# A change to a kernel

A Trainium2 kernel in Tile. Each change is traced through the code before it is run; then its result is given, and at the end why.

## The inputs

From the reference program:

~~~python
D_MODEL = 2048
BATCH = 1
SEQ = 256
DEPTH = 1
N_HEADS_A = 16
D_LAT = 256
D_HEAD_A = 128
D_ATTN = N_HEADS_A * D_HEAD_A
N_HEADS_IDX = 16
D_IDX = 64
TOPK_MAX = 256
Q_BLOCK = 128
D_RNN = 2048
N_BLK_RNN = 16
D_BLK_RNN = D_RNN // N_BLK_RNN
CONV_W = 4
LRU_C = 8.0
N_BUCKETS = 32
MAX_DIST = 128
ALPHA = (2 * DEPTH) ** 0.25
BETA = (8 * DEPTH) ** -0.25
LN_EPS = 1e-5
IN_SIZES = (N_HEADS_A * D_LAT, D_LAT, D_ATTN, N_HEADS_IDX * D_IDX, D_IDX, N_HEADS_IDX,
            D_RNN, D_RNN, D_MODEL, D_MODEL)
D_IN = sum(IN_SIZES)
SPLIT_POINTS = tuple(int(v) for v in np.cumsum(IN_SIZES)[:-1])
kernel_name = "hybrid_dsa_rglru_gated_deepnorm"
_drawn_inputs = setup_inputs
def setup_inputs(seed: int = 0) -> dict:
    key = jax.random.key(seed)
    ks = jax.random.split(key, 18)
    f32 = jnp.float32
    nrm = lambda k, shape, s: jax.random.normal(k, shape, f32) * s
    u = jax.random.uniform(ks[9], (DEPTH, D_RNN), f32, 0.9, 0.999)
    p = u ** (1.0 / LRU_C)
    lru_lambda = jnp.log(p) - jnp.log1p(-p)
    return {
        "x": jax.random.normal(ks[0], (BATCH, SEQ, D_MODEL), f32),
        "w_in": nrm(ks[1], (DEPTH, D_MODEL, D_IN), D_MODEL ** -0.5),
        "kv_norm_g": 1.0 + nrm(ks[2], (DEPTH, D_LAT), 0.02),
        "w_uv": nrm(ks[3], (DEPTH, N_HEADS_A, D_LAT, D_HEAD_A), D_LAT ** -0.5),
        "w_branch_a": nrm(ks[4], (DEPTH, D_ATTN, D_MODEL), BETA * D_ATTN ** -0.5),
        "conv_w": nrm(ks[5], (DEPTH, CONV_W, D_RNN), CONV_W ** -0.5),
        "conv_b": nrm(ks[6], (DEPTH, D_RNN), 0.02),
        "w_gate_a": nrm(ks[7], (DEPTH, N_BLK_RNN, D_BLK_RNN, D_BLK_RNN), D_BLK_RNN ** -0.5),
        "b_gate_a": nrm(ks[8], (DEPTH, D_RNN), 0.02),
        "w_gate_x": nrm(ks[10], (DEPTH, N_BLK_RNN, D_BLK_RNN, D_BLK_RNN), D_BLK_RNN ** -0.5),
        "b_gate_x": nrm(ks[11], (DEPTH, D_RNN), 0.02),
        "lru_lambda": lru_lambda,
        "w_branch_b": nrm(ks[12], (DEPTH, D_RNN, D_MODEL), BETA * D_RNN ** -0.5),
        "rel_bias": nrm(ks[13], (N_BUCKETS, N_HEADS_A), 0.5),
        "w_out": nrm(ks[14], (DEPTH, D_MODEL, D_MODEL), BETA * D_MODEL ** -0.5),
        "ln_g": 1.0 + nrm(ks[15], (DEPTH, D_MODEL), 0.02),
        "ln_b": nrm(ks[16], (DEPTH, D_MODEL), 0.02),
    }
def setup_inputs(seed=0):
    import zlib
    import numpy as np
    out = dict(_drawn_inputs(seed))
    spreads = {}
    factors = {'kv_norm_g': 8.0,
     'conv_b': 59.504,
     'w_gate_a': 32.112,
     'b_gate_a': 64.0,
     'b_gate_x': 64.0,
     'lru_lambda': 29.464,
     'rel_bias': 6.067,
     'ln_g': 7.535,
     'ln_b': 7.967,
     'w_gate_x': 8.0}
    for name, (base, spread) in spreads.items():
        noise = np.random.default_rng([zlib.crc32(name.encode()), seed]).standard_normal(out[name].shape)
        drawn = base * np.exp(spread * noise) if base else spread * noise
        out[name] = __import__('jax').numpy.asarray(drawn.astype(out[name].dtype))
    for name, factor in factors.items():
        out[name] = (out[name] * factor).astype(out[name].dtype)
    return out
~~~

## The kernel

This version passes the check below. Parts that the changes do not touch are left out, as marked.

~~~python
import math
from contextlib import ExitStack
import numpy as np
import concourse.bass as bass
import concourse.tile as tile
from concourse import mybir
from concourse._compat import with_exitstack
from concourse.masks import make_identity
F32 = mybir.dt.float32
F32R = mybir.dt.float32r
AF = mybir.ActivationFunctionType
OP = mybir.AluOpType
PSUM = bass.MemoryType.PSUM
DRAM = bass.MemoryType.DRAM
P = 128
T = 256
DM = 2048
KT = DM // P
# ... lines 19 to 27 left out
O_Q = 0
O_C = O_Q + NH * DL
O_AG = O_C + DL
O_QI = O_AG + DM
O_KI = O_QI + NI * DI
O_WI = O_KI + DI
O_XR = O_WI + NI
O_RG = O_XR + DM
O_GA = O_RG + DM
O_GB = O_GA + DM
A_K = DL + NI
A_Q = A_K + DI
NA = A_Q + 4 * P
VL = 512
HG = 4
SLAB = HG * VL
CHUNKS = ("ga", "ba", "gb", "bb")
def col_jobs():
# ... lines 46 to 60 stand in the diff
def layer(ctx, tc, ar, out):
    nc = tc.nc
    jobs = col_jobs()
    at, end = {}, 0
    for job in jobs:
        at[job] = end
        end += ticks(job)
    def pool(name, side=None, **kw):
        return tc.tile_pool(name=name, bufs=1, side=side, **kw)
    const = ctx.enter_context(pool("const"))
    wpool = ctx.enter_context(pool("wpool"))
    big = ctx.enter_context(pool("big"))
    ev = ctx.enter_context(pool("ev"))
    psum = ctx.enter_context(tc.tile_pool(name="psum", bufs=1, space=PSUM))
    dram = ctx.enter_context(tc.tile_pool(name="dram", bufs=1, space=DRAM))
    ctx.enter_context(tc.manual_schedule())
    def f(ap):
        return ap.bitcast(F32)
    def hi_of(hi, src):
# ... lines 80 to 95 stand in the diff
    def tick(t):
        for gen in agenda.pop(t, []):
            try:
                wait = next(gen)
            except StopIteration:
                continue
            spawn(t + (wait or 1), gen)
    zero = const.tile([P, P], mybir.dt.bfloat16, name="zero")
    nc.vector.memset(zero, 0.0)
    one = const.tile([P, 1], F32, name="one")
    nc.vector.memset(one, 1.0)
    nc.scalar.activation(one, one, AF.Copy)
    eps = const.tile([P, 1], F32, name="eps")
    nc.vector.memset(eps, EPS)
    ident = const.tile([P, P], F32, name="ident")
    make_identity(nc, ident)
    params = const.tile([P, 8, 16], F32, name="params")
    causal = const.tile([P, 2, T], F32, name="causal")
    mask = const.tile([P, 2, T], F32, name="mask")
    kvg = const.tile([P, DL], F32, name="kvg")
    relb = const.tile([P, P], F32, name="relb")
    c8 = const.tile([P, 16], F32, name="c8")
    nc8 = const.tile([P, 16], F32, name="nc8")
    xs = big.tile([P, KT, 2 * T], F32R, name="xs")
    dv = dram.tile([NH, VL], F32, name="dv")
    dz = [dram.tile([P, HG, VL], F32, name=f"dz{g}") for g in range(NH // HG)]
    tiles = [job for job in jobs if job[0] not in CHUNKS]
    halves, where = [], {}
    for job in jobs:
        if job[0] == "q" and job[1] % 8 == 6:
            where["uv", job[1] // 8] = len(halves)
            halves.append(("wuv", job[1] // 8, 0))
        for pc in range(8 if job[0] in CHUNKS else 2):
            step = seven(job) and (seven(job)[0], seven(job)[1][pc])
            if step and step[1] is not None:
                where[step] = len(halves)
# ... lines 132 to 137 stand in the diff
    st = {"load": 0, "split": 0}
    def load_to(n):
        while st["load"] < min(n, len(halves)):
            i = st["load"]
            kind, a, s = halves[i]
            st["load"] += 1
            if kind in ("s1b", "s2b"):
                continue
# ... lines 146 to 169 stand in the diff
            if NO + 24 <= i < NO + 28:
# ... lines 171 to 177 stand in the diff
                    pieces.append((hi, lo))
                parts[i] = pieces
            else:
                if kind == "s1b":
# ... lines 182 to 187 stand in the diff
                    raw = raws[i] if kind == "s1a" else raws.pop(i)
                    src = [(slice(0, 1024), raw)]
                if kind == "s2a":
                    nc.vector.tensor_sub(form[k], form[k], raw[:, :512])
                hi = wpool.tile([P, 1024], F32R, name=f"hi{i}", tag="hi", bufs=5)
                lo = wpool.tile([P, 1024], F32R, name=f"lo{i}", tag="lo", bufs=5)
                for c, v in src:
                    hi_of(hi[:, c], v)
                for c, v in src:
                    lo_of(lo[:, c], v, hi[:, c])
                parts[i] = (hi, lo)
            st["split"] += 1
# ... lines 200 to 202 left out
    def mm6(o, pairs):
        n = len(pairs)
        for i, ((sh, sl), (mh, ml)) in enumerate(pairs):
            nc.tensor.matmul(o, sh, mh, start=i == 0, stop=False)
            nc.tensor.matmul(o, sh, ml, start=False, stop=False)
            nc.tensor.matmul(o, sl, mh, start=False, stop=i == n - 1)
# ... lines 209 to 215 left out
    with pool("pha", side="right") as pha:
# ... lines 217 to 228 left out
        def split_a(k):
# ... lines 230 to 233 left out
            lo = pha.tile([P, NA], F32R, name=f"alo{k}", tag="alo", bufs=3)
# ... lines 235 to 244 left out
        for k in range(KT):
# ... lines 246 to 253 left out
            hi, lo = sp.pop(k)
# ... lines 255 to 266 left out
            last = k == KT - 1
# ... lines 268 to 283 left out
        nc.scalar.activation(z, ssq, AF.Sqrt, scale=scale, bias=eps)
# ... lines 285 to 293 left out
    gt = ctx.enter_context(pool("gt"))
# ... lines 295 to 298 left out
    cT = {}
# ... lines 300 to 304 left out
    def post_a():
        kd = idx.tile([P, 2, 2, DI], F32, name="kd")
        pa = [idx.tile([P, A_Q], F32, name=f"pa{t}") for t in range(2)]
        ssq = idx.tile([P, 2], F32, name="ssq")
        tmp = idx.tile([P, 3, 2], F32, name="rt")
        nc.scalar.activation(pa[0], psc[0][:, :A_Q], AF.Copy)
        nc.vector.tensor_copy(pa[1], psc[1][:, :A_Q])
        yield
        for t in range(2):
            for e in range(2):
                nc.gpsimd.tensor_copy(kd[:, t, e, :], pa[t][:, A_K:A_Q])
            nc.scalar.activation(wi[:, t, :], pa[t][:, DL:A_K], AF.Copy, scale=DI ** -0.5 * NI ** -0.5)
# ... lines 317 to 321 left out
        ks[0] = slot("ks")
        hi_of(ks[0][:, :T], psk[:, :T])
        for t in range(2):
            junk = tmp_tile(f"junk{t}", "s")
            nc.scalar.activation(junk, pa[t][:, :DL], AF.Square, accum_out=ssq[:, t:t + 1])
        yield
        lo_of(ks[0][:, T:], psk[:, :T], ks[0][:, :T])
        yield 48
        rstd = yield from rsqrt(ssq, [tmp[:, i, :] for i in range(3)], 1.0 / DL)
        yield
        for t in range(2):
            nc.vector.scalar_tensor_tensor(cn[t], pa[t][:, :DL], rstd[:, t:t + 1], kvg, op0=OP.mult, op1=OP.mult)
        yield 9
        ps = aux_tile("pscT").rearrange("p (d s) -> p d s", d=2)
        for d in range(2):
            for t in range(2):
# ... lines 338 to 344 stand in the diff
            lo_of(cT[d][:, T:], ps[:, d, :], cT[d][:, :T])
    def post_qi(i, ps):
        s = yield from evac(ps, f"qi{i}")
        yield
        q = qis[i] = slot(f"qis{i}")
        heads = [(slice(0, DI), slice(DI, P), slice(0, T)), (slice(DI, P), slice(0, DI), slice(T, 2 * T))]
        for own, other, c in heads:
            hi_of(q[own, c], s[own, :])
        yield
        for own, other, c in heads:
            lo_of(q[other, c], s[own, :], q[own, c])
    def scores(i):
        q, k = qis[i], ks[0].rearrange("p (a s) -> p a s", a=2)
        pss = [aux_tile(f"pss{i}_{g}") for g in range(2)]
# ... lines 359 to 364 left out
        for g in range(2):
            rl.append(idx.tile([P, 2 * T], F32, name=f"rl{i}_{g}", tag="rl", bufs=4))
            nc.scalar.activation(rl[g][:, P:T], pss[g][:, P:T], AF.Copy)
# ... lines 368 to 372 left out
        for g in range(2):
            nc.gpsimd.tensor_scalar(rl[g][:, :P], rl[g][:, :P], 0.0, None, op0=OP.max)
# ... lines 375 to 421 left out
    bias = {}
    def load_bias(h):
        b = att.tile([P, 2, T], F32, name=f"bias{h}", tag="bias", bufs=2)
# ... lines 425 to 430 left out
        bias[h] = b
    vs = {}
    def values(g):
# ... lines 434 to 436 left out
        hi, lo = parts.pop(i)
# ... lines 438 to 443 left out
        def post():
            hi = att.tile([P, 2, 4 * P], F32R, name=f"vh{g}", tag="vh", bufs=2)
            lo = att.tile([P, 2, 4 * P], F32R, name=f"vl{g}", tag="vl", bufs=2)
# ... lines 447 to 453 left out
    qs = {}
    def post_q(i, ps):
# ... lines 456 to 458 left out
        if d == 0:
            qs[h] = att.tile([P, 2, 2 * T], F32R, name=f"qs{h}", tag="qs", bufs=2)
        hi_of(qs[h][:, d, :T], s)
        yield
        lo_of(qs[h][:, d, T:], s, qs[h][:, d, :T])
    us = {}
    def head(h):
        q = qs.pop(h)
        ps = aux_tile(f"psl{h}").rearrange("p (r s) -> p r s", r=2)
        mm6(ps[:, 0, :], [((q[:, d, P:T], q[:, d, T + P:]), (cT[d][:, :T], cT[d][:, T:])) for d in range(2)])
        for d in range(2):
            c = cT[d].rearrange("p (a s) -> p a s", a=2)[:, :, :P]
# ... lines 471 to 473 left out
        bm = bias.pop(h)
        lg = att.tile([P, T + P], F32, name=f"lg{h}", tag="lg", bufs=2)
        lr = (lg[:, :T], lg[:, T:])
        sm = att.tile([P, 8], F32, name=f"sm{h}", tag="sm", bufs=2)
        nc.scalar.activation(lr[1], ps[:, 1, P:], AF.Copy)
        yield
        nc.vector.tensor_add(bm[:, 1, :P], bm[:, 1, :P], lr[1])
        for r in range(2):
            nc.vector.tensor_tensor_reduce(out=lr[r], in0=ps[:, r, :W[r]], in1=bm[:, r, :W[r]], op0=OP.add,
                                           op1=OP.max, scale=1.0, scalar=TAKEN, accum_out=sm[:, r:r + 1])
        yield
        nc.vector.tensor_scalar(sm[:, 2:4], sm[:, 0:2], -DL ** -0.5, None, op0=OP.mult)
        yield
        for r in range(2):
            nc.scalar.activation(lr[r], lr[r], AF.Exp, scale=DL ** -0.5, bias=sm[:, 2 + r:3 + r],
                                 accum_out=sm[:, 4 + r:5 + r])
        yield
# ... lines 491 to 497 stand in the diff
        for s in range(2):
            nc.tensor.transpose(ps[:, (1 + s) * P:(2 + s) * P], lr[0][:, s * P:(s + 1) * P], ident)
        yield
        p0 = att.tile([P, 2 * T], F32R, name=f"pa{h}", tag="pa", bufs=2)
        p1 = att.tile([P, 2, P], F32R, name=f"pb{h}", tag="pb", bufs=2)
        hi_of(p0[:, :T], ps[:, :T])
        hi_of(p1[:, 0, :], ps[:, T:T + P])
        yield
        lo_of(p0[:, T:], ps[:, :T], p0[:, :T])
        lo_of(p1[:, 1, :], ps[:, T:T + P], p1[:, 0, :])
        yield 5
        g, e = divmod(h, 4)
        hi, lo = vs[g]
        c = slice(e * P, (e + 1) * P)
        ps = aux_tile(f"pspv{h}")
        late = ps.rearrange("p (a t) -> p a t", a=2)[:, :, P:]
        nc.tensor.matmul(ps, hi[:, 0, c], p0, start=True, stop=False)
        nc.tensor.matmul(late, hi[:, 1, c], p1, start=False, stop=False)
        nc.tensor.matmul(late, lo[:, 1, c], p1, start=False, stop=False)
        nc.tensor.matmul(ps[:, :T], lo[:, 0, c], p0[:, :T], start=False, stop=True)
        yield
        s = yield from evac(ps, f"pv{h}")
        yield
# ... lines 521 to 527 stand in the diff
    gates = {}
    def post_ag(i, ps):
        g = gate_tile(f"ag{i}") if i % 2 == 0 else gates["ag", i - 1]
        gates["ag", i] = g
        c = slice(i % 2 * T, (i % 2 + 1) * T)
        s = yield from evac(ps, f"ag{i}")
        yield
        nc.scalar.activation(g[:, c], s, AF.Sigmoid)
        yield
        nc.gpsimd.tensor_mul(g[:, c], g[:, c], s)
    def post_ga(i, pss):
        for t in range(2):
            g = gates["ga", i, t] = gate_tile(f"ga{i}_{t}")
            nc.scalar.activation(g, pss[t], AF.Sigmoid)
# ... lines 542 to 548 stand in the diff
        for t in range(2):
            g = gates["ga", i, t]
            nc.vector.tensor_mul(g, g, pss[t])
            yield
    def gate_bb(i):
        for t in range(2):
            g = gates["gb", i, t]
            nc.scalar.activation(g, g, AF.Sigmoid)
            yield 2
    def post_bb(i, pss):
        gs = [gates.pop(("gb", i, t)) for t in range(2)]
        for t in range(2):
            nc.vector.tensor_mul(gs[t], gs[t], pss[t])
            nc.vector.tensor_add(gs[t], gs[t], gates.pop(("ga", i, t)))
            yield
        yield 1 if i == 3 else 5
        for e in range(2):
            ps = aux_tile(f"psm{i}_{e}").rearrange("p (d s) -> p d s", d=2)
            for d in range(2):
                for t in range(2):
                    c = slice((2 * e + d) * P, (2 * e + d + 1) * P)
                    nc.tensor.transpose(ps[:, d, t * P:(t + 1) * P], gs[t][:, c], ident)
            yield
            d = slice(4 * i + 2 * e, 4 * i + 2 * e + 2)
            hi_of(xs[:, d, :T], ps)
            lo_of(xs[:, d, T:], ps, xs[:, d, :T])
    def lru_consts():
        lam = params[:, 7, :]
        t = const.tile([P, 4, 16], F32, name="lru")
        m, e, z, q = (t[:, i, :] for i in range(4))
        nc.vector.tensor_scalar(m, lam, -1.0, None, op0=OP.mult)
# ... lines 580 to 606 left out
    ri = {}
    def load_wg(q):
        raw = rp.tile([P, 4, 2 * P], F32, name=f"wgr{q}", tag="wgr", bufs=1)
        nc.sync.dma_start(raw, ar["wg"][q])
        yield 7 if q == 0 else 14
        hi = rp.tile([P, 4, 2 * P], F32R, name=f"wgh{q}", tag="wgh", bufs=2)
        lo = rp.tile([P, 4, 2 * P], F32R, name=f"wgl{q}", tag="wgl", bufs=2)
        hi_of(hi, raw)
        yield
        lo_of(lo, raw, hi)
        wgs[q] = (hi, lo)
    def post_xr(n, ps):
        xp = rp.tile([P, T + 3], F32, name=f"xp{n}", tag="xp", bufs=2)
# ... lines 620 to 622 left out
        xc = rp.tile([P, T], F32, name=f"xc{n}", tag="xc", bufs=4)
        nc.vector.tensor_scalar(xc, xp[:, 0:T], params[:, 0, n:n + 1], params[:, 4, n:n + 1],
                                op0=OP.mult, op1=OP.add)
        for k in range(1, 4):
            yield
            nc.vector.scalar_tensor_tensor(xc, xp[:, k:k + T], params[:, k, n:n + 1], xc,
                                           op0=OP.mult, op1=OP.add)
        yield
        xcs = rp.tile([P, 2 * T], F32R, name=f"xcs{n}", tag="xcs", bufs=3)
        hi_of(xcs[:, :T], xc)
        yield
        lo_of(xcs[:, T:], xc, xcs[:, :T])
        yield 3 if n == 15 else 5 if n % 2 else 6
        hi, lo = wgs[n // 4]
        ps = aux_tile(f"psg{n}")
        for g in range(2):
# ... lines 639 to 645 stand in the diff
        nc.vector.tensor_mul(t[:, T:], t[:, T:], xc)
    def decay(n):
        r, w = ri[n][:, :T], v[:, n, :]
        nc.scalar.activation(w, r, AF.Tanh, scale=c8[:, n:n + 1])
# ... lines 650 to 656 stand in the diff
        w = v[:, 4 * q:4 * q + 4, :]
        nc.scalar.activation(w, w, AF.Sqrt)
        yield
        nc.vector.memset(w[:, :, 0:1], 1.0)
        for n in range(4 * q, 4 * q + 4):
            yield
            nc.gpsimd.tensor_mul(v[:, n, :], v[:, n, :], ri[n][:, T:])
    def post_rg(n, ps):
        s = yield from evac(ps, f"rg{n}")
        yield
        g = tmp_tile(f"g{n}", "g", 2)
        nc.scalar.activation(g, s, AF.Sigmoid)
        h = ri[n][:, T:]
        nc.vector.tensor_tensor_scan(h, ri[n][:, :T], v[:, n, :], 0.0, op0=OP.mult, op1=OP.add)
        yield
        nc.vector.tensor_mul(g, g, s)
        yield
# ... lines 674 to 680 stand in the diff
    def load_fin():
        for e in range(2):
            nc.gpsimd.dma_start(y[e], ar["xres"][e * P:(e + 1) * P, :])
            yield 14
        for e, k in enumerate(("lng", "lnb")):
# ... lines 686 to 709 stand in the diff
            nc.vector.tensor_sub(v[1], v[0], a11)
            nc.vector.tensor_sub(v[3], a12, v[1])
            yield
            for i in range(4):
                hi_of(dst[i][:, :, 0, :], v[i])
            yield 2
            for i in range(4):
# ... lines 717 to 722 stand in the diff
        split_to(i + 5)
        load_to(i + 9)
        def a(row, t):
            return xs[:, row, t * P:(t + 1) * P], xs[:, row, T + t * P:T + (t + 1) * P]
        todo = {"s1": ((1, a(k, 0), i, 0), (5, S[1, k], i, 1), (6, S[2, k], i + 1, 0), (7, S[3, k], i + 1, 1)),
                "s2": ((2, a(8 + k, 0), i, 0), (3, S[4, k], i, 1), (4, a(8 + k, 1), i + 1, 0))}[phase]
        if k == 0:
            for p, *_ in todo:
                ps7[p] = aux_tile(f"ps7_{p}")
        for p, (mh, ml), n, e in todo:
            hi, lo = (v[:, e * 512:(e + 1) * 512] for v in parts[n])
            nc.tensor.matmul(ps7[p], mh, hi, start=k == 0, stop=False)
            nc.tensor.matmul(ps7[p], mh, lo, start=False, stop=False)
            nc.tensor.matmul(ps7[p], ml, hi, start=False, stop=k == 7)
            if e == 1:
                split_to(i + 6)
                load_to(i + 10)
        for n in (i, i + 1):
            parts.pop(n)
# ... lines 742 to 771 stand in the diff
    spawn(25, rel())
    spawn(D0 + 20, lru_consts())
    for i in range(8):
        spawn(12 + 8 * (i // 2) + 2 * (i % 2), scores(i))
    spawn(13 + 4 * 7 + 6, top_keys())
    for h in range(NH):
        spawn(D0 + 8 * h + 9, load_bias(h))
        spawn(D0 + 8 * h + 20, head(h))
# ... lines 780 to 788 stand in the diff
    def products(o, w, i, d, xd, t, first=True):
        hi, lo = w[i] if isinstance(w, list) else (p[:, i * 512:(i + 1) * 512] for p in w)
        mh = xd[:, t * P:(t + 1) * P]
        ml = xd[:, T + t * P:T + (t + 1) * P]
        nc.tensor.matmul(o, mh, hi, start=first and d == 0, stop=False)
        nc.tensor.matmul(o, mh, lo, start=False, stop=False)
        nc.tensor.matmul(o, ml, hi, start=False, stop=d == KT - 1)
    def seams(t):
        nonlocal att_stack, att, rnn_stack, rp, dec_stack, v, fin, y, gb
        if t == D0:
            idx_stack.close()
            att_stack = ExitStack()
            att = att_stack.enter_context(pool("att", side="right"))
# ... lines 802 to 805 left out
        if t == G0 + 14:
            rnn_stack.close()
            dec_stack = ExitStack()
            v = dec_stack.enter_context(pool("dec", side="right")).tile([P, 16, T], F32, name="decay")
        if t == FIN:
            dec_stack.close()
            fin = ctx.enter_context(pool("fin", side="right"))
            y = [fin.tile([P, DM], F32, name=f"y{e}") for e in range(2)]
            gb = [fin.tile([P, DM], F32, name=f"gb{e}") for e in range(2)]
            spawn(t, load_fin())
    att_stack = att = rnn_stack = rp = dec_stack = v = fin = y = gb = None
    def chunk(kind, i):
        rhs = us if kind in ("ba", "bb") else {k: xs[:, k, :] for k in range(KT)}
        pss = [acc_tile(f"ps_{kind}{i}_{t}") for t in range(2)]
        phase, steps = seven((kind, i)) or (None, (None,) * 8)
        for qt in range(16):
            t, n = at[kind, i] + qt, where[(kind, i), qt // 2]
            seams(t)
            if qt % 2 == 0 and steps[qt // 2] is not None:
                seven_step(phase, steps[qt // 2])
                if steps[qt // 2] == 7:
                    spawn(t, after_s1() if phase == "s1" else after_s2())
            for e in range(2):
                products(pss[e], parts[n], qt % 2, qt, rhs[qt], e)
            if qt % 2:
                parts.pop(n)
            tick(t)
            if qt % 2 == 0:
                split_to(n + 5)
                load_to(n + 9)
        spawn(t + 1, posts[kind](i, pss))
    def pair(kind, i):
        t0 = at[kind, i]
        if kind == "q" and i % 8 == 6:
            spawn(t0, values(i // 8))
        pss = [acc_tile(f"ps_{kind}{i + e}") for e in range(2)]
        for qt in range(8):
            t = t0 + qt
            seams(t)
            high, e, half = qt < 4, qt // 2 % 2, qt % 2
            n0 = where[(kind, i), 0]
            n = n0 + 2 * e + half
            w = parts[n][0 if high else 1]
            for kk in range(8):
                mm(pss[e], w[:, kk * P:(kk + 1) * P], xs[:, half * 8 + kk, :], high, high and half + kk == 0,
                   not high and half == 1 and kk == 7)
            if not high:
                parts.pop(n)
            tick(t)
            split_to(n + 5 if not high else n0 + 5)
# ... lines 856 to 861 stand in the diff
        elif i % 2 == 0:
            pair(kind, i)
    st6 = [fin.tile([P, 4, 6], F32, name=f"st{t}") for t in range(2)]
    mv = [fin.tile([P, 2], F32, name=f"mv{t}") for t in range(2)]
    tmp = [fin.tile([P, 4], F32, name=f"lt{t}") for t in range(2)]
    def residual(t, c, e, ps, done=False):
        to = ps if done else y[t][:, c]
        if not done:
            nc.vector.scalar_tensor_tensor(to, y[t][:, c], ALPHA, ps, op0=OP.mult, op1=OP.add)
        nc.vector.bn_stats(st6[t][:, e, :], to)
        rows.append((t, c, to))
    eye = const.tile([P, P], F32R, name="eye")
# ... lines 874 to 882 stand in the diff
        v = y[1][:, 3 * 512:]
        hi_of(eye, ident)
        nc.scalar.activation(ay[0], v, AF.Copy, scale=ALPHA)
        yield
        nc.vector.scalar_tensor_tensor(ay[1], v, ALPHA, f(ay[0]), op0=OP.mult, op1=OP.subtract)
        for ec in range(3):
            yield 2
            g = gb[0][:, ec * 512:(ec + 1) * 512]
            hi_of(ng[ec], g)
            yield
            q = slice(32, 64)
            lo_of(ng[ec][q], g[q], ng[ec][q])
    def out_post(ec, pss):
        c = slice(ec * 512, (ec + 1) * 512)
        for t in range(2):
            residual(t, c, ec, pss[t])
            yield
        v = y[1][:, c]
        nc.vector.tensor_mul(v, v, gb[0][:, c])
        yield
        hi_of(yg[ec][0], v)
        yield
        lo_of(yg[ec][1], v, yg[ec][0])
    rows = []
    def normalise(t):
# ... lines 908 to 910 left out
        for c, v in [(c, v) for u, c, v in rows if u == t]:
            if c.start == 512:
                theirs.append((slice(512, 768), v[:, :256]))
# ... lines 914 to 950 left out
        for ec in order:
# ... lines 952 to 963 left out
        for ec in order:
# ... lines 965 to 980 left out
    t0 = end
    spawn(t0 + 32, scaled_rows())
    for ec in range(3):
# ... lines 984 to 996 left out
    for t in range(2):
# ... lines 998 to 1001 left out
        for n in range(NO + 24, NO + 32):
# ... lines 1003 to 1006 left out
            t0 += 1
            split_to(len(halves))
        residual(t, slice(3 * 512, 4 * 512), 3, ps, done=t == 1)
# ... lines 1010 to 1014 left out
def t5_bucket(dist):
    n = np.maximum(dist, 0)
    nf = np.maximum(n, 1).astype(np.float32)
    large = 16 + (np.log(nf / np.float32(16)) / np.float32(math.log(8.0)) * np.float32(16)).astype(np.int32)
    return np.where(n < 16, n, np.minimum(large, 31))
def lay_out(x, w_in, kv_norm_g, w_uv, w_branch_a, conv_w, conv_b, w_gate_a, b_gate_a,
            w_gate_x, b_gate_x, lru_lambda, w_branch_b, rel_bias, w_out, ln_g, ln_b):
    w = w_in[0]
    ar = {}
    ar["xT"] = x[0].T.reshape(KT, P, T)
    ar["xres"] = x[0]
    ar["wA"] = np.concatenate([w[:, O_C:O_C + DL], w[:, O_WI:O_WI + NI], w[:, O_KI:O_KI + DI],
                               w[:, O_QI:O_QI + 4 * P]], axis=1).reshape(KT, P, NA)
    src = {"qi": O_QI, "ag": O_AG, "q": O_Q, "xr": O_XR, "rg": O_RG}
    tiles = [job for job in col_jobs() if job[0] not in CHUNKS]
    wt = np.empty((len(tiles), P, KT, P), np.float32)
    for j, (kind, i) in enumerate(tiles):
        o = src[kind] + i * P
        wt[j] = w[:, o:o + P].reshape(KT, P, P).transpose(1, 0, 2)
    ar["wt"] = wt
    for kind, m in (("ga", w[:, O_GA:O_GA + DM]), ("gb", w[:, O_GB:O_GB + DM]),
                    ("ba", w_branch_a[0]), ("bb", w_branch_b[0]), ("o", w_out[0])):
# ... lines 1037 to 1042 stand in the diff
    ar["params"] = np.stack([c.reshape(16, P).T for c in cols], axis=1)
    ar["kvg"], ar["lng"], ar["lnb"] = kv_norm_g[:1], ln_g[:1], ln_b[:1]
    ar["relb"] = np.pad(rel_bias, ((0, P - 32), (0, P - NH)))
    t = np.arange(T)
    ar["causal"] = np.where(t[None, :] <= t[:, None], np.float32(0), np.float32(NEG)).reshape(2, P, T).transpose(1, 0, 2)
    ar["onehot"] = (np.arange(P)[:, None] == t5_bucket(T - 1 - np.arange(VL))[None, :]).astype(np.float32)
    return {k: np.ascontiguousarray(v) for k, v in ar.items()}
def kernel(**inputs):
    import concourse.bacc as _bacc
    from concourse.bass_utils import run_bass_kernel_spmd as _run
    arrays = lay_out(**{k: np.asarray(v) for k, v in inputs.items()})
    nc = _bacc.Bacc("TRN2", target_bir_lowering=False, num_devices=1)
    aps = {k: nc.dram_tensor(f"in_{k}", a.shape, mybir.dt.from_np(a.dtype), kind="ExternalInput").ap()
           for k, a in arrays.items()}
    out = nc.dram_tensor("out_0", (T, DM), F32, kind="ExternalOutput").ap()
# ... lines 1058 to 1060 left out
    return r.results[0]["out_0"].reshape(1, T, DM)
~~~

## The check

Each version is built for the chip and then run in the instruction-level simulator with its race detector on. The run must end, and the outputs must be finite and agree with the reference within bounds. A version can fail by a data race, a semaphore race, a deadlock, NaN or inf, wrong values, a read of memory that it has not written, or a refusal by the build. The simulator fills memory that was never written with NaN and refuses most reads of bytes that still belong to an earlier tile. Tile gives a tile its slot at its first write; tiles of one tag take their slots in the order in which the code first writes them, while other ready work may be reordered; a deadlock over slots is found when the kernel is built.

## Change 1, to the kernel above

~~~diff
--- before.py
+++ after.py
@@ -46,15 +46,20 @@
     jobs = [("qi", i) for i in range(4, 8)]
     jobs += [("ag", i) for i in range(16)]
     jobs += [("q", i) for i in range(2 * NH)]
-    jobs += [("ga", i) for i in range(3)] + [("ba", i) for i in range(4)]
+    jobs += [("ga", i) for i in range(2)] + [("ba", i) for i in range(4)]
     jobs += [("xr", i) for i in range(16)]
-    jobs += [("gb", i) for i in range(1, 4)] + [("rg", i) for i in range(16)]
+    jobs += [("gb", i) for i in range(1, 3)] + [("rg", i) for i in range(16)]
     jobs += [("bb", i) for i in range(4)]
     return jobs
 def seven(job):
     return {("ba", 1): ("s1", (0, None, 1, None, 2, None, 3, None)),
             ("ba", 2): ("s1", (4, None, 5, None, 6, None, 7, None)),
             ("ba", 3): ("s2", tuple(range(8)))}.get(job)
+def quarters(pair):
+    steps = [("j1", k) for k in range(8)] + [("j2", k) for k in range(8)]
+    steps += [("j3", k) for k in range(4)] + [("j4", k) for k in range(8)]
+    n = (0, 0, 0, 2, 2, 2, 2, 3, 2, 2, 1, 2, 2, 3, 2, 3)
+    return steps[sum(n[:pair]):sum(n[:pair + 1])]
 def ticks(job):
     return 16 if job[0] in CHUNKS else 4
 @with_exitstack
@@ -80,16 +85,22 @@
         nc.scalar.activation(hi, src, AF.Copy)
     def lo_of(lo, src, hi):
         nc.vector.tensor_sub(lo, src, f(hi))
+    accs, auxs = [0, 1, 2, 3], [4, 5, 6, 7]
+    def bank(n, name):
+        return psum.tile([P, 512], F32, name=name, tag=f"bank{n}", bufs=1)
     def acc_tile(name):
-        return psum.tile([P, 512], F32, name=name, tag="acc", bufs=4)
+        accs.append(accs.pop(0))
+        return bank(accs[-1], name)
     def aux_tile(name):
-        return psum.tile([P, 512], F32, name=name, tag="aux", bufs=4)
-    def slot(name, dt=F32R):
-        return big.tile([P, 2 * T], dt, name=name, tag="slot", bufs=16)
+        auxs.append(auxs.pop(0))
+        return bank(auxs[-1], name)
+    def slot(name, dt=F32R, late=False):
+        tag, bufs = ("late", 2) if late else ("slot", 14)
+        return big.tile([P, 2 * T], dt, name=name, tag=tag, bufs=bufs)
     def tmp_tile(name, tag, bufs=3):
         return ev.tile([P, T], F32, name=name, tag=tag, bufs=bufs)
-    def gate_tile(name):
-        return gt.tile([P, 2 * T], F32, name=name, tag="gate", bufs=16)
+    def gate_tile(name, tag="gate"):
+        return gt.tile([P, 2 * T], F32, name=name, tag=tag, bufs=8)
     agenda = {}
     def spawn(t, gen):
         agenda.setdefault(t, []).append(gen)
@@ -132,6 +143,10 @@
                 halves += [(step[0] + e, step[1], 0) for e in "ab"]
             where[job, pc] = len(halves)
             halves.append(("w" + job[0], job[1], pc) if job[0] in CHUNKS else ("wt", tiles.index(job), pc))
+        if job[0] == "q" and job[1] % 2:
+            for step in quarters(job[1] // 2):
+                where[step] = len(halves)
+                halves.append((*step, 0))
     NO = len(halves)
     halves += [("wo", ec, pc) for ec in range(4) for pc in range(8)]
     raws, parts = {}, {}
@@ -146,24 +161,44 @@
             if kind == "s1a":
                 nc.sync.dma_start(form[a], ar["wgb"][0, 4 + a // 2, :, a % 2, :])
             raw = wpool.tile([P, 1024], F32, name=f"raw{i}", tag="raw", bufs=4)
+            raws[i] = raw
+            if kind in ("j2", "j4"):
+                src = ar["wgb"][3] if kind == "j2" else ar["wga"][2]
+                nc.sync.dma_start(raw[:, :512], src[4 + a // 2, :, a % 2, :])
+                continue
             if kind == "wt":
                 src = ar["wt"][a, :, s * 8:(s + 1) * 8, :].rearrange("p k c -> p (k c)")
+            elif kind == "j1":
+                src = ar["wj"][a].rearrange("p k c -> p (k c)")
+            elif kind == "j3":
+                src = ar["wga"][2, a].rearrange("p k c -> p (k c)")
             elif kind in ("s1a", "s2a"):
                 src = ar["ws"][a + (8 if kind == "s2a" else 0)].rearrange("p k c -> p (k c)")
             else:
                 src = ar[kind][a, s].rearrange("p k c -> p (k c)")
             nc.sync.dma_start(raw, src)
-            raws[i] = raw
     form = {}
     def sums(i):
-        k, raw = halves[i][1], raws[i]
+        kind, k, _ = halves[i]
+        raw = raws[i]
+        if kind == "j1":
+            return nc.vector.tensor_sub(form[k], raw[:, 512:], raw[:, :512])
+        if kind == "j2":
+            return nc.vector.tensor_sub(form[k], raw[:, :512], form[k])
+        if kind == "j3":
+            for e in range(2):
+                c = slice(e * 512, (e + 1) * 512)
+                nc.vector.tensor_sub(raw[:, c], form[2 * k + e], raw[:, c])
+            return
+        if kind == "j4":
+            return nc.vector.tensor_sub(raw[:, 512:], form[k], raw[:, :512])
         nc.vector.tensor_sub(raw[:, 512:], raw[:, 512:], raw[:, :512])
         nc.vector.tensor_sub(form[k], form[k], raw[:, 512:])
     def split_to(n):
         while st["split"] < min(n, len(halves)):
             i = st["split"]
             kind, k, _ = halves[i]
-            if i + 1 < len(halves) and halves[i + 1][0] == "s1a":
+            if i + 1 < len(halves) and halves[i + 1][0] in ("s1a", "j1", "j2", "j3", "j4"):
                 load_to(i + 2)
                 sums(i + 1)
             load_to(i + 1)
@@ -171,7 +206,8 @@
                 raw = raws.pop(i)
                 pieces = []
                 for e in range(2):
-                    hi, lo = slot(f"wh{i}_{e}"), slot(f"wl{i}_{e}")
+                    late = i == NO + 27 and e == 1
+                    hi, lo = slot(f"wh{i}_{e}", late=late), slot(f"wl{i}_{e}", late=late)
                     c = raw[:, e * 512:(e + 1) * 512]
                     hi_of(hi, c)
                     lo_of(lo, c, hi)
@@ -182,6 +218,8 @@
                     raw = raws.pop(i - 1)
                     nc.vector.tensor_sub(raw[:, 512:], form[k], raw[:, :512])
                     src = [(slice(0, 512), form[k]), (slice(512, 1024), raw[:, 512:])]
+                elif kind in ("j1", "j2"):
+                    src = [(slice(0, 512), raws.pop(i)[:, :512]), (slice(512, 1024), form[k])]
                 elif kind == "s2b":
                     src = [(slice(0, 512), form[k])]
                 else:
@@ -338,7 +376,7 @@
                 nc.tensor.transpose(ps[:, d, t * P:(t + 1) * P], cn[t][:, d * P:(d + 1) * P], ident)
         yield
         for d in range(2):
-            cT[d] = slot(f"cT{d}")
+            cT[d] = slot(f"cT{d}", late=True)
             hi_of(cT[d][:, :T], ps[:, d, :])
         yield
         for d in range(2):
@@ -491,7 +529,7 @@
         nc.vector.reciprocal(sm[:, 6:8], sm[:, 4:6])
         yield
         for r in range(2):
-            nc.vector.tensor_scalar(lr[r], lr[r], sm[:, 6 + r:7 + r], None, op0=OP.mult)
+            nc.scalar.activation(lr[r], lr[r], AF.Copy, scale=sm[:, 6 + r:7 + r])
         yield 3
         ps = aux_tile(f"pspT{h}")
         nc.tensor.transpose(ps[:, :P], lr[1], ident)
@@ -521,7 +559,7 @@
         u = tmp_tile(f"ua{h}", "u", 2)
         nc.vector.tensor_mul(u, s, gates.pop(("ag", h))[:, h % 2 * T:(h % 2 + 1) * T])
         yield
-        us[h] = slot(f"ua{h}")
+        us[h] = slot(f"ua{h}", late=h > 13)
         hi_of(us[h][:, :T], u)
         yield
         lo_of(us[h][:, T:], u, us[h][:, :T])
@@ -542,7 +580,7 @@
             yield
     def post_gb(i, pss):
         for t in range(2):
-            g = gates["gb", i, t] = gate_tile(f"gb{i}_{t}")
+            g = gates["gb", i, t] = gate_tile(f"gb{i}_{t}", "form")
             nc.scalar.activation(g, pss[t], AF.Copy)
             yield
     def post_ba(i, pss):
@@ -639,7 +677,7 @@
             c = slice(g * P, (g + 1) * P)
             mm6(ps[:, g * T:(g + 1) * T], [((hi[:, n % 4, c], lo[:, n % 4, c]), (xcs[:, :T], xcs[:, T:]))])
         yield
-        t = ri[n] = slot(f"ri{n}", F32)
+        t = ri[n] = slot(f"ri{n}", F32, late=n > 13)
         nc.scalar.activation(t[:, :T], ps[:, :T], AF.Sigmoid, bias=params[:, 5, n:n + 1])
         nc.scalar.activation(t[:, T:], ps[:, T:], AF.Sigmoid, bias=params[:, 6, n:n + 1])
         yield
@@ -650,7 +688,7 @@
         nc.scalar.activation(r, r, AF.Exp, scale=nc8[:, n:n + 1])
         yield
         a2 = tmp_tile(f"a2{n}", "u", 2)
-        nc.scalar.activation(a2, r, AF.Square)
+        nc.gpsimd.tensor_mul(a2, r, r)
         yield
         nc.vector.scalar_tensor_tensor(w, a2, 1.0, w, op0=OP.add, op1=OP.mult)
     def roots(q):
@@ -674,7 +712,7 @@
         u = tmp_tile(f"ub{n}", "u", 2)
         nc.vector.tensor_mul(u, h, g)
         yield
-        us[n] = slot(f"ub{n}")
+        us[n] = slot(f"ub{n}", late=n > 13)
         hi_of(us[n][:, :T], u)
         yield
         lo_of(us[n][:, T:], u, us[n][:, :T])
@@ -686,24 +724,31 @@
             nc.gpsimd.dma_start(gb[e], ar[k].to_broadcast([P, DM]))
             yield 14
     S = {}
-    def quarter_sums():
+    def load_quarters(n):
         x = []
         for j in range(8):
-            x.append(gate_tile(f"form{j}"))
+            x.append(gate_tile(f"form{n}_{j}", "form"))
             form[j] = x[j]
             nc.gpsimd.dma_start(x[j].rearrange("p (k t) -> p k t", k=2),
                                 ar["xT"][2 * j:2 * j + 2].rearrange("k p t -> p k t"))
-        yield 24
+        return x
+    def four(x, j):
+        first, second = (x[e].rearrange("p (k t) -> p k t", k=2) for e in (j, j + 4))
+        return [v[:, :, c] for v in (first, second) for c in (slice(0, P), slice(P, T))]
+    def rows2(t):
+        return t.rearrange("p (k t) -> p k t", k=2)
+    def quarter_sums():
+        x = load_quarters(1)
+        yield 12
         def piece(tag, bufs, n=1):
             t = att.tile([P, n, 2, 2, P], F32R, name=f"s_{tag}{len(S)}", tag=tag, bufs=bufs)
             return [t[:, i] for i in range(n)]
-        homes = [("qs", "vh"), ("qs", "vl"), ("vh", "vl"), ("bias", "bias", "pa", "pa")]
+        homes = [("vh", "vl"), ("qs", "bias", "bias"), ("qs", "pa", "pa"), ("vh", "vl")]
         for j in range(4):
-            yield 4 if j == 0 else 2
+            yield (1, 3, 4, 2)[j]
             dst = [p for tag in homes[j] for p in piece(tag, 2, 1 if tag in ("bias", "pa") else 2)]
-            first, second = (x[e].rearrange("p (k t) -> p k t", k=2) for e in (j, j + 4))
-            a11, a21, a12, a22 = (v[:, :, c] for v in (first, second) for c in (slice(0, P), slice(P, T)))
-            v = [tmp_tile(f"sum{j}_{i}", tag, bufs).rearrange("p (k t) -> p k t", k=2)
+            a11, a21, a12, a22 = four(x, j)
+            v = [rows2(tmp_tile(f"sum{j}_{i}", tag, bufs))
                  for i, (tag, bufs) in enumerate((("g", 2), ("g", 2), ("u", 2), ("r", 3)))]
             nc.vector.tensor_add(v[0], a21, a22)
             nc.vector.tensor_sub(v[2], a11, a21)
@@ -717,6 +762,98 @@
                 lo_of(dst[i][:, :, 1, :], v[i], dst[i][:, :, 0, :])
                 for e in range(2):
                     S[i + 1, 2 * j + e] = (dst[i][:, e, 0, :], dst[i][:, e, 1, :])
+    SJ = {}
+    def early_sums():
+        x = load_quarters(0)
+        yield 16
+        homes = {(s, j): slot(f"sj{s}_{j}").rearrange("p (k e t) -> p k e t", k=2, e=2)
+                 for s, j in [(1, j) for j in range(4)] + [(s, j) for j in range(4) for s in (2, 4)]}
+        for j in range(4):
+            yield 3
+            a11, a21, a12, a22 = four(x, j)
+            v = {s: rows2(tmp_tile(f"sumj{j}_{s}", tag, 2)) for s, tag in ((1, "g"), (2, "g"), (4, "u"))}
+            nc.vector.tensor_add(v[1], a21, a22)
+            nc.vector.tensor_sub(v[2], v[1], a11)
+            nc.vector.tensor_sub(v[4], a12, v[2])
+            yield
+            for s in v:
+                hi_of(homes[s, j][:, :, 0, :], v[s])
+            yield 2
+            for s in v:
+                lo_of(homes[s, j][:, :, 1, :], v[s], homes[s, j][:, :, 0, :])
+                for e in range(2):
+                    SJ[s, 2 * j + e] = (homes[s, j][:, e, 0, :], homes[s, j][:, e, 1, :])
+    def late_sum(j):
+        d, e = (rows2(tmp_tile(f"s3{i}_{j}", "s")) for i in "de")
+        x = [f(xs[:, 2 * j:2 * j + 2, c:c + P]) for c in (0, P, T, T + P)]
+        nc.gpsimd.tensor_sub(d, x[0], x[1])
+        nc.gpsimd.tensor_sub(e, x[2], x[3])
+        nc.gpsimd.tensor_add(d, d, e)
+        yield 2
+        if j % 2:
+            hi, lo = (causal[:, i, :].bitcast(F32R) for i in range(2))
+        else:
+            hi, lo = (ev.tile([P, T], F32R, name=f"s3{i}_{j}", tag="g", bufs=2) for i in "hl")
+        hi, lo = rows2(hi), rows2(lo)
+        hi_of(hi, d)
+        yield
+        lo_of(lo, d, hi)
+        for i in range(2):
+            SJ[3, 2 * j + i] = (hi[:, i, :], lo[:, i, :])
+    psj = {}
+    cq = {}
+    def quarter_step(job, k):
+        i = where[job, k]
+        split_to(i + 5)
+        load_to(i + 9)
+        def a(row, t):
+            return xs[:, row, t * P:(t + 1) * P], xs[:, row, T + t * P:T + (t + 1) * P]
+        todo = {"j1": lambda: ((1, a(k, 0)), (5, SJ[1, k])),
+                "j2": lambda: ((3, SJ[4, k]), (6, SJ[2, k])),
+                "j3": lambda: ((7, SJ[3, 2 * k]), (7, SJ[3, 2 * k + 1])),
+                "j4": lambda: ((2, a(8 + k, 0)), (4, a(8 + k, 1)))}[job]()
+        if k == 0:
+            for n, p in zip((3, 7), sorted({p for p, _ in todo})):
+                psj[p] = bank(n, f"psj_{p}")
+        for e, (p, (mh, ml)) in enumerate(todo):
+            hi, lo = (v[:, e * 512:(e + 1) * 512] for v in parts[i])
+            last = k == (3 if job == "j3" else 7) and (p != 7 or e == 1)
+            nc.tensor.matmul(psj[p], mh, hi, start=k == 0 and (p != 7 or e == 0), stop=False)
+            nc.tensor.matmul(psj[p], mh, lo, start=False, stop=False)
+            nc.tensor.matmul(psj[p], ml, hi, start=False, stop=last)
+        parts.pop(i)
+        split_to(i + 6)
+        load_to(i + 10)
+    def after_j1():
+        for n, p in (("a", 1), ("c", 5)):
+            cq[n] = gate_tile(f"cq_{n}")
+            nc.scalar.activation(cq[n], psj[p], AF.Copy)
+            yield
+    def after_j2():
+        for n in "bd":
+            cq[n] = gate_tile(f"cq_{n}")
+        nc.vector.tensor_add(cq["b"], psj[6], cq["a"])
+        yield
+        nc.gpsimd.tensor_add(cq["c"], cq["c"], cq["b"])
+        yield 2
+        nc.vector.tensor_add(cq["d"], psj[3], cq["c"])
+    def after_j3():
+        nc.vector.tensor_add(cq["b"], psj[7], cq["b"])
+        yield
+        nc.vector.tensor_add(cq["c"], psj[7], cq["c"])
+    def after_j4():
+        nc.vector.tensor_add(cq["a"], psj[2], cq["a"])
+        yield
+        nc.vector.tensor_sub(cq["b"], cq["b"], psj[4])
+        accs.insert(0, 3)
+        auxs.insert(0, 7)
+        gates["gb", 3, 0], gates["gb", 3, 1] = cq["d"], cq["c"]
+        yield 20
+        for t, n in enumerate("ab"):
+            gates["ga", 2, t] = cq[n]
+            nc.scalar.activation(cq[n], cq[n], AF.Sigmoid)
+            yield
+    after = {"j1": after_j1, "j2": after_j2, "j3": after_j3, "j4": after_j4}
     ps7 = {}
     def seven_step(phase, k):
         i = where[phase, k]
@@ -742,30 +879,34 @@
         split_to(i + 7)
         load_to(i + 11)
     def after_s1():
-        u = {p: att.tile([P, 512], F32, name=f"u{p}", tag="bias", bufs=2) for p in (1, 3)}
+        u = [att.tile([P, 2, 512], F32, name=f"u{i}", tag="qs", bufs=2) for i in range(2)]
+        u1, u3, u4, c22 = u[0][:, 0, :], u[0][:, 1, :], u[1][:, 0, :], u[1][:, 1, :]
+        nc.scalar.activation(u1, ps7[1], AF.Copy)
+        nc.vector.tensor_add(u4, ps7[6], u1)
+        nc.vector.tensor_add(u3, ps7[7], u4)
+        yield
+        nc.vector.tensor_add(c22, ps7[5], u3)
+        nc.vector.tensor_add(u4, ps7[5], u4)
+        ps7["u"] = u1, u3, u4, c22
+    def after_s2():
+        u1, u3, u4, c22 = ps7["u"]
+        nc.vector.tensor_add(u1, ps7[2], u1)
+        nc.vector.tensor_sub(u3, u3, ps7[4])
         for t in range(2):
-            gates["gb", 0, t] = gate_tile(f"gb0_{t}")
-        u4, c22 = gates["gb", 0, 0], gates["gb", 0, 1]
-        nc.scalar.activation(u[1], ps7[1], AF.Copy)
-        nc.vector.tensor_add(u4, ps7[6], u[1])
-        nc.vector.tensor_add(u[3], ps7[7], u4)
-        yield
-        nc.vector.tensor_add(c22, ps7[5], u[3])
-        nc.vector.tensor_add(u4, ps7[5], u4)
-        ps7["u"] = u
-    def after_s2():
-        u, c12 = ps7["u"], gates["gb", 0, 0]
-        nc.vector.tensor_add(u[1], ps7[2], u[1])
-        nc.vector.tensor_sub(u[3], u[3], ps7[4])
-        yield
-        nc.vector.tensor_add(c12, ps7[3], c12)
-        for t in range(2):
-            g = gates["ga", 3, t] = gate_tile(f"ga3_{t}")
-            nc.scalar.activation(g, u[1 + 2 * t], AF.Sigmoid)
+            gates["gb", 0, t] = gate_tile(f"gb0_{t}", "form")
+        yield
+        nc.vector.tensor_add(gates["gb", 0, 0], ps7[3], u4)
+        nc.scalar.activation(gates["gb", 0, 1], c22, AF.Copy)
+        for t, v in enumerate((u1, u3)):
+            g = gates["ga", 3, t] = gate_tile(f"ga3_{t}", "form")
+            nc.scalar.activation(g, v, AF.Sigmoid)
     posts = {"qi": post_qi, "ag": post_ag, "q": post_q, "ga": post_ga, "ba": post_ba, "xr": post_xr,
              "rg": post_rg, "gb": post_gb, "bb": post_bb}
     D0, C0, G0 = at["q", 0], at["xr", 0], at["gb", 1]
-    spawn(at["ga", 0] + 4, quarter_sums())
+    spawn(D0 - 16, early_sums())
+    for j, pair in enumerate((11, 11, 12, 12)):
+        spawn(D0 + 8 * pair - (4 if j < 2 else -1) + j % 2, late_sum(j))
+    spawn(at["ga", 0] + 3, quarter_sums())
     spawn(0, post_a())
     for i in range(4):
         spawn(1 + i, post_qi(i, psq[i]))
@@ -780,9 +921,9 @@
     for q in range(4):
         spawn(C0 + 4 if q == 0 else C0 + 16 * q - 3, load_wg(q))
     for n in range(16):
-        spawn(G0 + 14 + 2 * n, decay(n))
+        spawn(G0 + 14 + 4 * n // 3, decay(n))
     for q in range(4):
-        spawn(G0 + 50 + q, roots(q))
+        spawn(G0 + 37 + q // 2, roots(q))
     for i in range(4):
         spawn(at["bb", i] + 4, gate_bb(i))
     FIN = at["bb", 1]
@@ -856,6 +997,14 @@
             load_to(n + 9 if not high else n0 + 9)
             if not high and half:
                 spawn(t + 1, posts[kind](i + e, pss[e]))
+        if kind == "q":
+            for job, k in quarters(i // 2):
+                if (job, k) == ("j1", 0):
+                    accs.remove(3)
+                    auxs.remove(7)
+                quarter_step(job, k)
+                if k == (3 if job == "j3" else 7):
+                    spawn(t0 + 8, after[job]())
     for kind, i in jobs:
         if kind in CHUNKS:
             chunk(kind, i)
@@ -874,9 +1023,9 @@
     mcol = const.tile([P, P], F32R, name="mcol")
     mrow = const.tile([P, P], F32R, name="mrow")
     minus = const.tile([P, 2], F32, name="minus")
-    ay = [gt.tile([P, 512], F32R, name=f"ay{e}", tag="gate", bufs=16) for e in range(2)]
-    yg = [[gt.tile([P, 512], F32R, name=f"yg{ec}_{e}", tag="gate", bufs=16) for e in range(2)] for ec in range(3)]
-    ng = [gt.tile([P, 512], F32R, name=f"ng{ec}", tag="gate", bufs=16) for ec in range(3)]
+    ay = [gt.tile([P, 512], F32R, name=f"ay{e}", tag="gate", bufs=8) for e in range(2)]
+    yg = [[gt.tile([P, 512], F32R, name=f"yg{ec}_{e}", tag="gate", bufs=8) for e in range(2)] for ec in range(3)]
+    ng = [gt.tile([P, 512], F32R, name=f"ng{ec}", tag="form", bufs=8) for ec in range(3)]
     def scaled_rows():
         nc.vector.memset(f(mcol), 0.0)
         nc.vector.memset(minus, -1.0)
@@ -1037,6 +1186,8 @@
         ar["w" + kind] = m.reshape(8, 2, P, 4, 512).transpose(3, 0, 2, 1, 4)
     ar["ws"] = np.stack([w[:, O_GA + 3 * 512:O_GA + 4 * 512].reshape(KT, P, 512),
                          w[:, O_GB:O_GB + 512].reshape(KT, P, 512)], axis=2)
+    ar["wj"] = np.stack([w[:DM // 2, O_GA + 2 * 512:O_GA + 3 * 512].reshape(KT // 2, P, 512),
+                         w[:DM // 2, O_GB + 3 * 512:O_GB + 4 * 512].reshape(KT // 2, P, 512)], axis=2)
     ar["wuv"] = w_uv[0].reshape(4, 4, 2, P, P).transpose(0, 3, 2, 1, 4).reshape(4, 1, P, 2, 4 * P)
     ar["wg"] = np.stack([w_gate_a[0], w_gate_x[0]], axis=2).reshape(4, 4, P, 2 * P).transpose(0, 2, 1, 3)
     cols = [*conv_w[0], conv_b[0], b_gate_a[0], b_gate_x[0], lru_lambda[0]]
~~~

### Trace

1. The hunks in order.
- Job lists: `ga` loses job 2 and `gb` loses job 3; `quarters` spreads 28 steps over 16 q pairs.
- PSUM: tags `acc`/`aux` become eight one-buffer `bank{n}` tags.
- `slot` 16 becomes 14 plus `late` 2. `gate` 16 becomes `gate` 8 plus `form` 8.
- Halves, `load_to`, `sums`, `split_to`: kinds j1 to j4, and array `wj`.
- `cT`, `us`, `ri`, `wh/wl`: late slots. `post_gb`: tag `form`.
- `head`: the scaling moves to ScalarE. `decay`: the square moves to GpSimd.
- `load_quarters`, `quarter_sums`, `early_sums`, `late_sum`, `quarter_step`, `after_j1` to `after_j4`.
- `after_s1/s2`: `u` moves to `qs`. Spawn times, the hook in `pair`, and the tags of `ay/yg/ng`.

2. Step counts: 2·4=8 for pairs 3–6 (j1); 3+2+2+1=8 for pairs 7–10 (j2); 2+2=4 for pairs 11–12 (j3); 3+2+3=8 for pairs 13–15 (j4). The total of 28 closes on `steps`, and no job crosses a pair. Pair p starts at D0+8p and its steps come after its last tick.

3. Is the algebra right? j1 makes T1=b12−b11 and P1=a11·b11, P5=S1·T1. j2 makes T2=b22−T1, P3=S4·b22, P6=S2·T2. j3 takes T2−b11=b22−b12 with S3=a11−a21. j4 takes T2−b21 with a22.
The results are a=P1+P2, b=P1+P6+P7−P4, c=P1+P6+P5+P7, d=P1+P6+P5+P3. These are the four Winograd blocks; `gates["gb", 3, 0], gates["gb", 3, 1] = cq["d"], cq["c"]` puts two of them in place and `gates["ga", 2, t] = cq[n]` the other two. Closed.

4. PSUM. At j1 step 0 the lines `accs.remove(3)` and `auxs.remove(7)` reserve banks 3 and 7. j1 uses 1→3, 5→7; j2 uses 3→3, 6→7; j3 uses 7→3; j4 uses 2→3, 4→7. Each job starts a pair after its predecessor's readers are spawned, and two live tiles never share a bank. In j3, `start=k == 0 and (p != 7 or e == 0)` starts the group once. Closed.

5. `slot` with 14. `qis` (8) and `ks` (1) are free after the scores. `early_sums` writes 12 slots from about D0+3. us0 and us1 take the other two. S1 tiles are freed at D0+32, 40, 48 and 56, and the S2/S4 pairs from D0+64 on. us[h] is written at about D0+8h+40, so us2 at D0+56 finds a free slot; us6 at D0+88 also does. us14 and us15 want `late`: cT is last read by head 15 at D0+140, us14 comes at D0+152. `ri` and `ub` exchange slots one for one; `wh/wl` take 14+2. Closed.

6. `form` with 8. `load_quarters(0)` fills all eight at D0−16. The j1 sum of k=0 overwrites `form[0]` near D0+23, while the early sums read x[3], x[7] by D0+21. The last j4 sum is emitted by D0+128, and `load_quarters(1)` comes at D0+131. Closed.

7. `quarter_sums`: first trip at D0+144 on `vh`/`vl` (vs[2] last read by head 11 at D0+124); then D0+150 on `qs`, `bias` (heads 14, 15 read them by about D0+141); D0+157 on `qs`, `pa` (head 15's PV at D0+156); D0+162 on `vh`/`vl`. All fall after the release. Closed.

8. `late_sum`: j=0 and 1 are ready at about D0+88, j3 k=0,1 at D0+96; j=2 and 3 at about D0+101, k=2,3 at D0+104. The `g` pair of j=0 is released by k=0 before j=2 writes at D0+99. Any later reads of `causal` would stand in left-out lines. No fault shown.

9. Engines and memories. `nc.gpsimd.tensor_mul(a2, r, r)` and the GpSimd adds on `cq` touch SBUF only, as the Trainium skill on PSUM requires. The VectorE adds take one PSUM input each. The Copy with a [P,1] scale is an ordinary ACTIVATE operand by the Trainium skill on ScalarE. Closed.

10. `gate` with 8. `post_ag` makes one tile per even i, so eight `ag` tiles fill the tag by D0. Tile (2m, 2m+1) is released when head 2m+1 executes `nc.vector.tensor_mul(u, s, gates.pop(...))`.
The yields of a head started at s: Copy at s+1, bias add at s+2, `sm` at s+3, Exp at s+4, reciprocal at s+5, scale at s+6 (the plain `yield` follows the reciprocal), transposes at s+9, hi at s+10, lo at s+11, PV at s+16, u no earlier than s+18. The yield inside `evac` makes it s+19.
With s=D0+8h+20 the releases are: head 1 at D0+47, head 3 at D0+63, head 5 at D0+79, head 7 at D0+95.

11. Who takes these slots? `spawn(t0 + 8, after[job]())` runs `after_j1` at D0+56: `cq_a` takes head 1's slot. After one `yield`, `cq_c` is first written on ScalarE at D0+57. The next slot belongs to ag2/ag3 and is released at D0+63 at the earliest. Does something free another slot sooner? No: all eight are `ag`, and ag4 comes at D0+79.
Second case: `after_j2` at D0+88 writes `cq_b` (ag4/5, D0+79, free). Then `yield`, `yield 2`, and `nc.vector.tensor_add(cq["d"], psj[3], cq["c"])` is at D0+91. Its slot is ag6/7, released by head 7's VectorE multiply at D0+95 or later.

12. Does the later release still get through? The body is under `tc.manual_schedule()`. If each engine keeps code order, `cq_d` on VectorE waits for a VectorE instruction behind it, which the Trainium skill on PSUM calls a strict FIFO queue: a closed circle. `cq_c` blocks ScalarE likewise: the splits after D0+57 put `hi_of` behind it on ScalarE, their `lo_of` sits on VectorE ahead of head 3's multiply.
If ready work were moved ahead, neither circle would exist, since head 3 and head 7 read no `cq` and no bank 3 or 7. The name of the schedule points to code order; its definition is not printed.

13. The next on `gate`: ga0 at D0+144 takes ag8 and ag10 (D0+111, D0+127); ga1 at D0+160 takes ag12 and ag14 (D0+143, D0+159). These fit. Only `cq_c` and `cq_d` come too early.

14. Values, PSUM, `slot` and `form` hold. The one fault found is the `gate` tag: `cq_c` at D0+57 asks for a slot freed at D0+63, and `cq_d` at D0+91 for one freed at D0+95 on its own queue. In code order this is a slot deadlock, met at the build with `cq_c` first. The forecast is deadlock, with a pass left open if the builder moves the heads' work ahead.

Verdict before the run: it deadlocks (chance of passing: 40 in 100).

### Result

The version deadlocked.

~~~text
DeadlockException: Deadlock detected!
Tile cq_c_3164 (needed by I-3165, InstActivation from kernel.py::830) is waiting for a slot of tag 'gate' of pool 'gt' (bufs=8); all of that tag's slots are held by ag10_1645, ag12_1786, ag14_1893, ag2_1129, ag4_1283, ag6_1407, ag8_1525, cq_a_3143.
Tile raw87_3238 (needed by I-3239, InstDMACopy from kernel.py::179) is waiting for a slot of tag 'raw' of pool 'wpool' (bufs=4); all of that tag's slots are held by raw83_3075, raw84_3087, raw85_3100, raw86_3123.
If the tiles on a line above must be live at the same time, raise bufs= for their tag or give some of them another tag.
  line 1209, in kernel: with tile.TileContext(nc) as tc:
~~~

## Trying a fix

Steps 11 and 12 found it: `cq_c_3164` asks for a ninth `gate` slot while seven `ag` tiles and `cq_a_3143` hold all 8. `raw87_3238` likely follows, its splits being stuck. Both early writes, `cq_c` and `cq_d`, must follow their releases without holding a needed PSUM bank.

~~~diff
--- before.py
+++ after.py
@@ -814,5 +814,5 @@
                 "j4": lambda: ((2, a(8 + k, 0)), (4, a(8 + k, 1)))}[job]()
         if k == 0:
-            for n, p in zip((3, 7), sorted({p for p, _ in todo})):
+            for n, p in zip((7,) if job == "j3" else (3, 7), sorted({p for p, _ in todo})):
                 psj[p] = bank(n, f"psj_{p}")
         for e, (p, (mh, ml)) in enumerate(todo):
@@ -826,8 +826,12 @@
         load_to(i + 10)
     def after_j1():
-        for n, p in (("a", 1), ("c", 5)):
-            cq[n] = gate_tile(f"cq_{n}")
-            nc.scalar.activation(cq[n], psj[p], AF.Copy)
-            yield
+        held = causal.rearrange("p a t -> p (a t)")
+        cq["a"] = gate_tile("cq_a")
+        nc.scalar.activation(cq["a"], psj[1], AF.Copy)
+        yield
+        nc.scalar.activation(held, psj[5], AF.Copy)
+        yield 12
+        cq["c"] = gate_tile("cq_c")
+        nc.gpsimd.tensor_copy(cq["c"], held)
     def after_j2():
         for n in "bd":
@@ -836,5 +840,5 @@
         yield
         nc.gpsimd.tensor_add(cq["c"], cq["c"], cq["b"])
-        yield 2
+        yield 11
         nc.vector.tensor_add(cq["d"], psj[3], cq["c"])
     def after_j3():
~~~

P5 waits in `causal` from D0+57 and reaches `cq_c` at D0+69, after head 3's release and before `late_sum(1)` writes `causal` at D0+87. With j3 in bank 7, P3 stays in bank 3 until `cq_d` at D0+100, before `after_j3` changes `cq_c`. No space is added. The risks are a left-out reader of `causal` and a later slot circle, such as `ga1` near D0+160, that the first one hid. Chance of passing: 66 in 100.

The patched version was refused by the build.

~~~text
DOES NOT COMPILE: [INTERNAL_ERROR] [NCC_INLA001] Unhandled exception with message: === BIR verification failed ===
Reason: Instruction output is consumed by FP32r matmult I-4089 but is not rounded to FP32r
Instruction: I-378
Opcode: DMACopy
Instruction Source: (DMACopy: I-378)Source Kernel "kernel:"File "kernel.py",line 291
Output index: 0
Argument AP:
Access Pattern: [[512,128],[1,512]]
Offset: 0
Memory Location: {causal_87}@SB<0,17856>(128x2048)#Internal DebugInfo: <causal_87||[128, 2, 256]>
[cut]
~~~

### A second try, on top of the first

The run shows the deadlock gone; a fault of the change that it hid now shows, apart from the first patch. The message, cut at its end, names DMACopy I-378, writing all 512 columns of `causal_87`, whose bytes FP32r matmult I-4089 consumes unrounded. `causal` is an F32 tile filled by that DMA. In `late_sum` the line `causal[:, i, :].bitcast(F32R)` makes it the home of S3 for odd j, and j3 feeds that to matmuls. `hi_of` rewrites it first, but the verifier holds each writer of this tile, the DMA too, to rounding. The first patch's `held` feeds no matmul. The odd sums need an F32R tile of their own. At D0+87 `slot` holds six `us` and at most two S2/S4 tiles of 14, so it has room.

~~~diff
--- before.py
+++ after.py
@@ -792,5 +792,6 @@
         yield 2
         if j % 2:
-            hi, lo = (causal[:, i, :].bitcast(F32R) for i in range(2))
+            home = slot(f"s3_{j}")
+            hi, lo = home[:, :T], home[:, T:]
         else:
             hi, lo = (ev.tile([P, T], F32R, name=f"s3{i}_{j}", tag="g", bufs=2) for i in "hl")
~~~

Both halves of the new tile are written by `hi_of` and `lo_of` as F32R, so no unrounded writer is left. It takes one slot from D0+87 to D0+95 and one from about D0+99 to D0+103, while `us` holds at most nine, so no slot wait arises. `causal` stays F32 for P5 only. A second unrounded operand, a left-out reader of `causal` or wrong values in the simulator could still show. Chance of passing: 77 in 100.

The patched version passed the check.

The last run confirms that both faults are gone for the check; nothing was run on a chip. The patch cures: `cq_c` and `cq_d` come later, at the price of one more GpSimd copy, and the change's reuse of `causal` for S3 is given up. That no left-out line reads `causal` between D0+57 and D0+87 was a guess. "`causal` stays F32 for P5 only" is false: its DMA still fills it. The second try clears the first patch too lightly with "`held` feeds no matmul": its Copy is also an F32 write into the tile that `late_sum` then bitcast, so by that try's own rule it was a second unrounded writer, though the message names only the DMA. "about D0+99" is D0+100. No run tested the `cq_d` hunks alone.

## Why change 1 failed

The deciding rule, that a tile needs a slot at its first write and, while all of its tag's slots are held, gets none until an earlier tile is released, comes from the check's text and the message. The wait never ends here because the head work that frees the next slot comes behind the first write of `cq_c` in the order kept. Before the change `gate` had sixteen slots and no `cq` tiles, so eight `ag` tiles left room.

The second fault has its own rule, shown by the build's message: every input load and every arithmetic instruction that writes the tile of an FP32r matmul operand must round to FP32r; in this kernel an F32 memset, `nc.vector.memset(f(mcol), 0.0)`, is let through. The refusal named an earlier write, so a bitcast and a later rounded rewrite did not satisfy the verifier. Before the change no S3 operand lay in `causal`.

On a chip. The build stops while the instructions are being ordered, so no program exists and nothing reaches a chip.

The trace in hindsight. The forecast was right; steps 10 and 11 decided it, and step 14 named `cq_c` first.

Step 7's "last read by head 11 at D0+124" (20+88+16) and "head 15's PV at D0+156" hold by the yields of `head`. Its conclusion stands. Step 11's "all eight are `ag`" is false once `cq_a` is written: seven `ag` tiles and `cq_a`, as the message prints.

Step 12 guessed the meaning of the schedule from its name; the result settles that the later head work was not moved ahead. Step 8 looked at `causal` only for later readers, and its "No fault shown" missed the unrounded operand, as did step 14's "Values, PSUM, `slot` and `form` hold. The one fault found is the `gate` tag". The `cq_d` circle, at D0+91, was never met by a run on its own; the patched version does not have it, writing `cq_d` at D0+100.

To carry over. When a change takes slots from a tag or adds tiles to it under a manual schedule, compute for each tile the tick of its first write and the tick of the last read that frees its slot. Where the write comes first, ask whether that read can still run while the write waits. If the mend is a delay, recheck the PSUM bank whose reader it moves. When it reuses an F32 tile as an FP32r matmul operand through a bitcast, check every writer of that tile, the first load included.
